# A change to a kernel

A Trainium2 kernel in Tile. Each change is traced through the code before it is run; then its result is given, and at the end why.

## The inputs

From the reference program:

~~~python
D_MODEL = 1024
BATCH = 1
SEQ = 256
DEPTH = 2
GRID_W = 64
CTX_LEN = 256
Q_BLOCK = 128
ROPE_THETA = 10000.0
EPS = 1e-6
NA_HEADS = 4
NA_DH = 64
NA_KH = 8
NA_KW = 16
HY_W = 256
HY_SHORT = 3
HY_BANDS = 16
HY_EMB = 1 + 2 * HY_BANDS
HY_FFN = 64
HY_FAST_DECAY = 0.3
HY_SLOW_DECAY = 1.5
HY_TARGET = 1e-2
GQA_HEADS = 4
GQA_KV = 2
GQA_DH = 64
DIFF_HEADS = 4
DIFF_DH = 32
DIFF_DV = 64
N_BRANCH = 4
BRANCH_W = 256
PEER_HEADS = 8
PEER_NKEYS = 128
PEER_DK = 128
PEER_TOPK = 16
PEER_EXPERTS = PEER_NKEYS * PEER_NKEYS
PEER_CHUNK = 128
NA_W = NA_HEADS * NA_DH
GQA_QW = GQA_HEADS * GQA_DH
GQA_KVW = GQA_KV * GQA_DH
DIFF_QW = DIFF_HEADS * 2 * DIFF_DH
DIFF_VW = DIFF_HEADS * DIFF_DV
_SPLITS = (NA_W, NA_W, NA_W, 3 * HY_W, GQA_QW, GQA_KVW, GQA_KVW, DIFF_QW, DIFF_QW, DIFF_VW, N_BRANCH * D_MODEL)
SPLIT_IDX = tuple(int(s) for s in np.cumsum(_SPLITS)[:-1])
IN_W = int(sum(_SPLITS))
kernel_name = 'hybrid_diffusion_na_hyena_gqa_diff_peer'
~~~

The reference program's inputs, by name, type and shape:

~~~text
x: float32 [1, 256, 1024]
c: float32 [1, 1024]
ctx: float32 [1, 256, 1024]
c_ctx: float32 [1024]
w_mod: float32 [2, 1024, 6144]
b_mod: float32 [2, 6144]
norm1_g: float32 [2, 1024]
norm2_g: float32 [2, 1024]
w_in: float32 [2, 1024, 6912]
na_rpb: float32 [2, 4, 15, 31]
hy_short_w: float32 [2, 3, 768]
hy_short_b: float32 [2, 768]
hy_w1: float32 [2, 33, 64]
hy_b1: float32 [2, 64]
hy_w2: float32 [2, 64, 64]
hy_b2: float32 [2, 64]
hy_w3: float32 [2, 64, 64]
hy_b3: float32 [2, 64]
hy_w4: float32 [2, 64, 512]
hy_freq: float32 [2, 3, 64]
hy_bias: float32 [2, 256]
gqa_qn: float32 [2, 64]
gqa_kn: float32 [2, 64]
diff_lq1: float32 [2, 32]
diff_lk1: float32 [2, 32]
diff_lq2: float32 [2, 32]
diff_lk2: float32 [2, 32]
diff_subln: float32 [2, 64]
w_branch: float32 [2, 4, 256, 1024]
w_out: float32 [2, 1024, 1024]
peer_wq: float32 [2, 1024, 1024]
peer_keys: float32 [2, 8, 2, 128, 64]
peer_u: float32 [2, 16384, 1024]
peer_v: float32 [2, 16384, 1024]
final_g: float32 [1024]
~~~

## The kernel

This version passes the check below. Parts that the changes do not touch are left out, as marked.

~~~python
import math
from contextlib import ExitStack
import numpy as np
import concourse.bass as bass
import concourse.tile as tile
from concourse import mybir
F32 = mybir.dt.float32
F32R = mybir.dt.float32r
U32 = mybir.dt.uint32
I32 = mybir.dt.int32
AF = mybir.ActivationFunctionType
ALU = mybir.AluOpType
AX = mybir.AxisListType
PSUM = bass.MemoryType.PSUM
DRAM = bass.MemoryType.DRAM
P = 128
D = 1024
KD = 8
T = 512
EPS = 1e-6
DEPTH = 2
NU_MOD = 24
NEG = -1e30
TWO_PI = 2.0 * math.pi
C1 = 6.28125
C2 = float(np.float32(TWO_PI - 6.28125))
# ... lines 27 to 32 stand in the diff
CO_C64, CO_S64 = CO_MASK + 256, CO_MASK + 256 + 128
CO_C32, CO_S32 = CO_S64 + 128, CO_S64 + 128 + 64
N_CST = CO_S32 + 64
FO_WIN, FO_ZT, FO_DFT = 0, 1024, 1280
N_FC = FO_DFT + 512
SM_BMOD, SM_G1, SM_G2, SM_FG, SM_SHORT, SM_SUBLN = 0, 48, 56, 64, 72, 96
N_SM = 97
FS_FB, FS_W1, FS_W4 = 0, 6, 6 + 192
# ... lines 41 to 56 stand in the diff
        for i in range(32):
# ... lines 58 to 70 stand in the diff
    c = np.zeros((P, N_CST), f32)
    k = np.zeros((P, N_KEEP), f32)
    x = np.zeros((P, N_FC), f32)
    k[:, CO_ID:CO_ID + 128] = np.eye(P, dtype=f32)
# ... lines 75 to 84 left out
    fwd = np.concatenate([cos, s_nyq], axis=1)
# ... lines 86 to 92 left out
    inv = np.concatenate([ire, iim], axis=0)
# ... lines 94 to 98 left out
    wb = (ww * bands).astype(f32)
# ... lines 100 to 106 left out
    lo = np.clip(col - 8, 0, 48)
# ... lines 108 to 110 left out
    rows, cols = (np.arange(256) // 64).astype(f32), (np.arange(256) % 64).astype(f32)
    for half, oc, os in ((16, CO_C64, CO_S64), (8, CO_C32, CO_S32)):
# ... lines 113 to 119 left out
        c[:, oc:oc + 2 * w4] = np.concatenate(parts_c, 1).reshape(2, P, w4).transpose(1, 0, 2).reshape(P, 2 * w4)
        c[:, os:os + 2 * w4] = np.concatenate(parts_s, 1).reshape(2, P, w4).transpose(1, 0, 2).reshape(P, 2 * w4)
    return k, c, x
def lay_out(i):
    g = {k: np.asarray(v) for k, v in i.items()}
    a = {}
    h = np.concatenate([g['ctx'][0], g['x'][0]], axis=0)
    a['hT'] = h.T.reshape(KD, P, T).transpose(1, 0, 2)
    cc = np.stack([g['c_ctx'], g['c'][0]], axis=1)
    a['cT'] = cc.reshape(KD, P, 2).transpose(1, 0, 2)
    a['cR'] = cc.T
    a['kc'], a['cst'], a['fc'] = constants()
    def cols(w):
        m = w.shape[1] // 128
        return list(w.reshape(KD, P, m, 128).transpose(2, 1, 0, 3).reshape(m, P, 1024))
# ... lines 135 to 150 stand in the diff
            'gate': gates, 'out': cols(g['w_out'][l]), 'wq': cols(g['peer_wq'][l]),
        }
        for k, w in parts.items():
            for m, u in enumerate(w):
                U[l, k, m] = u
        sm = np.zeros((P, N_SM), np.float32)
        sm[:, SM_BMOD:SM_BMOD + 48] = g['b_mod'][l].reshape(48, P).T
        sm[:, SM_G1:SM_G1 + 8] = g['norm1_g'][l].reshape(8, P).T
        sm[:, SM_G2:SM_G2 + 8] = g['norm2_g'][l].reshape(8, P).T
        sm[:, SM_FG:SM_FG + 8] = g['final_g'].reshape(8, P).T
        sw = np.concatenate([g['hy_short_w'][l], g['hy_short_b'][l][None]], axis=0)
        sm[:, SM_SHORT:SM_SHORT + 24] = sw.reshape(4, 6, P).transpose(2, 1, 0).reshape(P, 24)
        sm[:, SM_SUBLN] = np.tile(g['diff_subln'][l], 2)
        SM.append(sm)
        fs = np.zeros((64, N_FS), np.float32)
        fs[:, FS_FB:FS_FB + 3] = g['hy_freq'][l].T
        fs[:, FS_FB + 3:FS_FB + 6] = np.stack([g['hy_b1'][l], g['hy_b2'][l], g['hy_b3'][l]], axis=1)
# ... lines 168 to 170 left out
        fs[:, FS_W4:FS_W4 + 512] = g['hy_w4'][l]
        FS.append(fs)
        RB.append(np.concatenate([g['gqa_qn'][l]] * 4 + [g['gqa_kn'][l]] * 2 + [g['diff_lq1'][l], g['diff_lk1'][l],
# ... lines 174 to 182 stand in the diff
    a['HB'] = np.stack(HB)
    a['keys'] = g['peer_keys'].transpose(0, 2, 4, 1, 3).reshape(DEPTH, P, 1024)
    pad = np.zeros((DEPTH, 4, 15, 127), np.float32)
    pad[..., 48:79] = g['na_rpb'][..., ::-1]
    a['rpb'] = pad
    a['U'] = g['peer_u'].reshape(DEPTH, P, P, KD, P).transpose(0, 2, 4, 3, 1).reshape(DEPTH, P, P, D)
    a['UR'] = g['peer_u'][0]
    a['V'] = g['peer_v'].reshape(DEPTH, P, P, D).transpose(0, 2, 1, 3)
    return {k: np.ascontiguousarray(v) for k, v in a.items()}
def run_all(gen):
    for _ in gen:
        pass
class Filler:
    def __init__(self):
        self.q = []
    def add(self, *gens):
        self.q += gens
    def step(self):
        while self.q:
            try:
                next(self.q[0])
                return True
            except StopIteration:
                self.q.pop(0)
        return False
    def flush(self):
        while self.step():
            pass
    def weave(self, main, per_step):
        due = 0.0
        for _ in main:
            due += per_step
# ... lines 215 to 222 stand in the diff
    keep = ctx.enter_context(tc.tile_pool(name="keep", bufs=1))
    wp = ctx.enter_context(tc.tile_pool(name="wp", bufs=2))
    sml = ctx.enter_context(tc.tile_pool(name="sml", bufs=2))
    psp = ctx.enter_context(tc.tile_pool(name="psp", bufs=1, space=PSUM))
    dr = ctx.enter_context(tc.tile_pool(name="dr", bufs=1, space=DRAM))
    def tap(name, t, c0=0):
        if dbg is not None and name in dbg:
            sp.dma_start(dbg[name][..., c0:], t[..., c0:])
    def mm_tile():
        return psp.tile([P, 512], F32, name="mm", bufs=3)
    def at_tile():
        return psp.tile([P, 512], F32, name="at", bufs=3)
    tick = [0]
    def po_tile():
        tick[0] ^= 1
        return psp.tile([P, 512], F32, name=f"po{tick[0]}")
    order = unit_order()
# ... lines 240 to 258 stand in the diff
            return r
        def split(self, upto):
            while self.split_to < min(upto, len(order)):
# ... lines 262 to 276 stand in the diff
            self.split(self.n + (1 if end else 2))
            if not end:
                self.load(self.n + 3)
            r = self.hl.pop(self.n)
            self.n += 1
            return r
    c0x = ctx.enter_context(ExitStack())
    c0 = c0x.enter_context(tc.tile_pool(name="c0", bufs=1))
    stx = ctx.enter_context(ExitStack())
    start = stx.enter_context(tc.tile_pool(name="start", bufs=1))
    un = Units()
# ... lines 288 to 297 stand in the diff
    s_acc = hT
    ones = keep.tile([P, P], F32, name="ones")
    dve.memset(ones, 1.0)
    epst = keep.tile([P, 1], F32, name="epst")
    dve.memset(epst, EPS)
    act.activation(cT, cT, AF.Silu)
    mods = [keep.tile([P, 48, 2], F32, name=f"mod{l}") for l in range(DEPTH)]
    coefs = [keep.tile([P, 4, KD, 2], F32, name=f"coef{l}") for l in range(DEPTH)]
    SMs = [keep.tile([P, N_SM], F32, name=f"small{l}") for l in range(DEPTH)]
    nh = keep.tile([P, KD, T], F32R, name="nh")
    nl = keep.tile([P, KD, T], F32R, name="nl")
    def transpose(o, i):
        pe.transpose(o, i, ident)
    def mm3(ps, w, x, first, last):
        pe.matmul(ps, w[0], x[0], start=first, stop=False)
        pe.matmul(ps, w[0], x[1], start=False, stop=False)
        pe.matmul(ps, w[1], x[0], start=False, stop=last)
    def rstd_of(dst, raw, inv, m):
        act.activation(dst, raw, AF.Abs_reciprocal_sqrt, bias=epst, scale=inv)
        dve.tensor_scalar(m, raw, inv, EPS, op0=ALU.mult, op1=ALU.add)
# ... lines 318 to 331 stand in the diff
        def sum(self, k):
            pe.matmul(self.ps[:, :self.n], ones, self.sq.pop(k)[:, :self.n], start=(k == 0), stop=(k == KD - 1))
        def result(self):
            n = self.n
            r = self.sqp.tile([P, T], F32, name="n_r", bufs=1)
            rstd_of(r[:, :n], self.ps[:, :n], 1.0 / D, self.sqp.tile([P, T], F32, name="n_t", bufs=1)[:, :n])
            return r
    def norm_apply(r, coef, ia, ib, t0, sqp, tok=None):
        for k in range(KD):
            x = sqp.tile([P, T], F32, name="n_x", bufs=3)
            dve.tensor_tensor(x[:, t0:], hT[:, k, t0:], r[:, :T - t0], op=ALU.mult)
            for s in range(2):
                if 256 * s >= t0:
                    sl = slice(256 * s, 256 * s + 256)
                    act.activation(x[:, sl], x[:, sl], AF.Identity, bias=coef[:, ib, k, s:s + 1],
                                   scale=coef[:, ia, k, s:s + 1])
            if tok is not None:
                if k % 4 == 0:
                    pt = at_tile()
                transpose(pt[:, (k % 4) * 128:(k % 4) * 128 + 128], x[:, :128])
                if k % 4 == 3:
                    act.activation(tok[:, (k - 3) * 128:(k + 1) * 128], pt, AF.Copy)
            act.activation(nh[:, k, t0:], x[:, t0:], AF.Copy)
            dve.tensor_tensor(nl[:, k, t0:], x[:, t0:], nh[:, k, t0:].bitcast(F32), op=ALU.subtract)
    def sine(dst, x, k):
        dve.tensor_scalar(k, x, 1.0 / TWO_PI, MAGIC, op0=ALU.mult, op1=ALU.add)
        dve.tensor_scalar(k, k, MAGIC, None, op0=ALU.subtract)
# ... lines 359 to 361 left out
        act.activation(dst, x, AF.Sin)
    def coef_of(l, u):
        mod, S = mods[l], SMs[l]
        for (o, g, sc, sh) in ((0, SM_G1, 1, 0), (2, SM_G2, 4, 3)):
            if u == 8 * sc + 8:
# ... lines 367 to 398 stand in the diff
    for l in range(DEPTH):
# ... lines 400 to 414 stand in the diff
        q0 = 256 if last else 0
        n = T - q0
        lam_init = 0.8 - 0.6 * math.exp(-0.3 * l)
        S, mod, coef = SMs[l], mods[l], coefs[l]
        with ExitStack() as ex:
            ew = ex.enter_context(tc.tile_pool(name=f"nw{l}", bufs=1))
            if l:
# ... lines 422 to 432 stand in the diff
            un.split(un.n + 1)
            norm_apply(r, coef, 0, 1, 0, ew)
            tap(f"n{l}h", nh.bitcast(F32))
            tap(f"n{l}l", nl.bitcast(F32))
        if l == 0:
            stx.close()
# ... lines 439 to 444 stand in the diff
            cst = mix.tile([P, N_CST], F32, name="cst")
            pool.dma_start(cst, I['cst'])
            spec = mix.tile([P, 5, 256], F32, name="spec")
            def spectra():
                FS, WIN, ZT, hb, fd = k4()[:64, :N_FS], k4(), k1()[:64], k1()[:1], k2()
                pool.dma_start(FS, I['FS'][l])
                pool.dma_start(ZT, I['fc'][:64, FO_ZT:FO_ZT + 256])
                pool.dma_start(WIN, I['fc'][:, FO_WIN:FO_WIN + 1024])
                pool.dma_start(hb, I['HB'][l])
                pool.dma_start(fd, I['fc'][:, FO_DFT:FO_DFT + 512])
                yield
                hs, hx, sk = k1()[:64], k1()[:64], k1()[:64]
# ... lines 457 to 506 left out
            def qk():
                return mix.tile([P, 2, T], F32, name="qk", bufs=4)
            def vt():
                return mix.tile([P, 4, 256], F32, name="v", bufs=3)
            def k4():
                return wk.tile([P, 1024], F32, name="k4", bufs=4)
            def k2():
                return wk.tile([P, 512], F32, name="k2", bufs=6)
            def k1():
                return wk.tile([P, 256], F32, name="k1", bufs=K1)
            LATE, K1 = (2, 8) if l else (2, 5)
            def y_pair():
                return wk.tile([P, 2, T], F32R, name="yh"), wk.tile([P, 2, T], F32R, name="yl")
# ... lines 520 to 523 left out
            def proj_n(ws, tt, ps):
                sl = slice(tt * 128, tt * 128 + 128)
# ... lines 526 to 532 left out
            def proj_na(t):
                for key, t0 in (("q", q0), ("k", 0)):
                    dst = t[key] = qk()
# ... lines 536 to 569 left out
            def proj_gqa(t):
                t["q"], t["k"], t["v"] = qk(), qk(), vt()
                late = []
                for part, nhd in ((0, 4), (1, 2)):
                    dst = t["q"] if part == 0 else t["k"]
                    w = pair('gqa')
                    goff = 0 if part == 0 else 256
                    for tt in range(q0 // 128 if part == 0 else 0, 4):
                        ps = mm_tile()
                        proj_n(w, tt, ps[:, :256])
                        x, sq = k1(), k1()
                        wd = nhd * 64
                        act.activation(x, ps[:, :256], AF.Copy)
                        if part == 1:
                            act.activation(t["v"][:, tt, :128], x[:, 128:], AF.Copy)
                        dve.tensor_tensor(sq[:, :wd], x[:, :wd], x[:, :wd], op=ALU.mult)
# ... lines 586 to 592 stand in the diff
                        if tt >= 2:
                            rope(sq[:, :wd].rearrange("p (h d) -> p h d", d=64), x3, CO_C64, CO_S64, tt - 2, nhd, 16)
                            x = sq
                        if len(late) == LATE:
                            turned(*late.pop(0))
                        late.append((dst, x, tt, nhd // 2))
                        if tt % 2:
                            yield
                for z in late:
                    turned(*z)
                yield
            def proj_diff(t):
# ... lines 605 to 607 left out
                late = []
# ... lines 609 to 652 left out
            def hyena(t, y):
# ... lines 654 to 678 left out
                yh, yl = y["y"] = y_pair()
                for s in range(s0, 2):
                    for c in range(2):
# ... lines 682 to 686 left out
                        sl = slice(s * 256, s * 256 + 256)
# ... lines 688 to 690 left out
            def soft_a(ps, nk, scale, bias=None):
                E = k2()
                st = wk.tile([P, 4], F32, name="at_s", bufs=8)
# ... lines 694 to 717 left out
            def attn(kind, t, y):
                tq, tk, tv = t["q"], t["k"], t["v"]
                yh, yl = y["y"] = y_pair()
                units = [(seg, c, hf, tt) for seg in range(q0 // 256, 2) for c in range(2) for hf in range(2) for tt in range(2)]
                st = {}
# ... lines 723 to 763 left out
                def s3(u):
# ... lines 765 to 774 left out
                    if hf == 1:
                        sl = slice(seg * 256, seg * 256 + 256)
# ... lines 777 to 779 left out
            def diff(t, y):
                dq, dk, dv = t["q"], t["k"], t["v"]
                yh, yl = y["y"] = y_pair()
                units = [(tt, h) for tt in range(q0 // 128, 4) for h in range(4)]
                st = {}
# ... lines 785 to 807 left out
                def s3(u):
                    tt, h = u
                    nk = 256 * (tt // 2 + 1)
                    if h == 0:
                        st["po", tt] = po_tile()
                    po, PT = st["po", tt], st.pop(("PT", u))
# ... lines 814 to 819 left out
                    sq = k1().rearrange("p (h d) -> p h d", d=64)
                    ms = wk.tile([P, 4], F32, name="g_ms")
                    r = wk.tile([P, 4], F32, name="g_r")
# ... lines 823 to 829 stand in the diff
                    tt, h = u
                    if h < 3:
                        return
                    o = st.pop(("o", tt))
                    ps = at_tile()
# ... lines 835 to 838 left out
                    split_to(yh[:, :, tt * 128:(tt + 1) * 128], yl[:, :, tt * 128:(tt + 1) * 128], o2)
                yield from pipeline((s1, s2, s3, s4), units)
            def merge(y, first):
                yh, yl = y["y"]
                for c in range(KD):
                    w = un.next('gate')
                    pg = mm_tile()
                    proj_t(w, pg, q0)
                    sg = k2()
# ... lines 848 to 864 stand in the diff
            def ytap(b, y):
                tap(f"y{l}_{b}h", y["y"][0].bitcast(F32), q0)
                tap(f"y{l}_{b}l", y["y"][1].bitcast(F32), q0)
            fill.add(proj_na(tn))
            fill.weave(spectra(), 0.7)
            fill.flush()
            lam()
            tap(f"naq{l}", tn["q"], q0)
            fill.add(proj_gqa(tg))
            fill.weave(attn("na", tn, ys[0]), 0.35)
            fill.flush()
            tap(f"gq{l}", tg["q"], q0)
            ytap(0, ys[0])
            fill.add(proj_diff(td), merge(ys[0], True))
# ... lines 879 to 897 left out
            up = px.enter_context(tc.tile_pool(name=f"up{l}", bufs=1))
            mtok = None if last else up.tile([P, D], F32, name="mtok")
            with ExitStack() as ex:
                ew = ex.enter_context(tc.tile_pool(name=f"ew2{l}", bufs=2))
                rm = Rms(q0, ew)
                for c in range(KD):
                    w = un.next('out')
                    ps = mm_tile()
                    proj_t(w, ps, q0)
                    if c > 0:
                        rm.sum(c - 1)
                    for s in range(q0 // 256, 2):
                        sl = slice(s * 256, s * 256 + 256)
                        dve.scalar_tensor_tensor(hT[:, c, sl], ps[:, sl], mod[:, 16 + c, s:s + 1], hT[:, c, sl],
                                                 op0=ALU.mult, op1=ALU.add)
# ... lines 913 to 919 stand in the diff
        d0 = q0 + NG * 128
        nd = T - d0
        ND = nd // 128
        NB = nd // 32
        ne, own = NE[l], NE_OWN[l]
        gd = dr.tile([4, NB, P, 32, 32], F32, name=f"gd{l}")
# ... lines 926 to 932 stand in the diff
            return eng.tensor_tensor(lo, r, h.bitcast(F32), op=ALU.subtract)
# ... lines 934 to 941 stand in the diff
            if j >= P:
                return
            w = us.pop(j)
            ps = po_tile()
            for k in range(KD):
                sl = slice(k * 128, k * 128 + 128)
                mm3(ps[:, :nd], (w[0][:, sl], w[1][:, sl]), (nh[:, k, d0:], nl[:, k, d0:]), k == 0, k == KD - 1)
            z = free.pop(0)
# ... lines 950 to 963 left out
        def early(upto):
            while nu[0] < upto:
                u_next()
                yield
        gabuf = up.tile([P, own, nd], F32, name="ga")
        free = list(range(ne))
# ... lines 970 to 980 stand in the diff
                    if e < P:
                        q.append(rows())
                        pool.indirect_dma_start(out=q[-1], out_offset=None, in_=tab,
                                                in_offset=bass.IndirectOffsetOnAxis(ap=gix[:, p, e:e + 1], axis=0))
                    if e < 2:
                        continue
                    e -= 2
                    g = q.pop(0)
                    if p == 0:
                        dve.scalar_tensor_tensor(g, g, 1.0, mtok, op0=ALU.mult, op1=ALU.mult, accum_out=dot[:, e:e + 1])
                    elif e == 0:
                        dve.tensor_scalar(acc, g, dot[:, e:e + 1], None, op0=ALU.mult)
                    else:
                        dve.scalar_tensor_tensor(acc, g, dot[:, e:e + 1], acc, op0=ALU.mult, op1=ALU.add)
                    yield
# ... lines 996 to 1001 stand in the diff
                    transpose(ps[:, k * 128:(k + 1) * 128], acc[:, (4 * h + k) * 128:(4 * h + k + 1) * 128])
                for k in range(4):
                    c = 4 * h + k
                    dve.scalar_tensor_tensor(hT[:, c, :128], ps[:, k * 128:(k + 1) * 128], mod[:, 40 + c, 0:1],
                                             hT[:, c, :128], op0=ALU.mult, op1=ALU.add)
                yield
# ... lines 1008 to 1013 stand in the diff
            iT = tk.tile([P, nd], F32, name="iT")
            jT = tk.tile([P, nd], F32, name="jT")
            gT = tk.tile([P, nd], F32, name="gT")
            KEYS = tk.tile([P, 1024], F32, name="keys")
            pool.dma_start(KEYS, I['keys'][l])
            rep = tk.tile([P, 256], F32, name="rep")
            bits = tk.tile([P, 16], U32, name="bits")
            dve.memset(bits, 15)
            def top16(v, ix, x):
                nn = x.shape[-1]
# ... lines 1024 to 1053 left out
            gp = tx.enter_context(tc.tile_pool(name=f"gp{l}", bufs=2))
# ... lines 1055 to 1057 left out
            def select(i):
# ... lines 1059 to 1075 left out
                sl = gp.tile([P, 2, 8, 16], U32, name="sl", bufs=1)
# ... lines 1077 to 1157 left out
            def both(a, b, na):
                live = True
                for _ in b:
                    for _ in range(na):
                        if live:
                            live = next(a, 0) is None
                    yield
                run_all(a)
# ... lines 1166 to 1168 left out
            def routing():
                first = range(NG, NG + 2)
                for u in range(0, 8, 2):
# ... lines 1172 to 1180 stand in the diff
                for i in range(NG + 1, NT):
                    more = lists((i + 1,), range(8)) if i + 1 < NT else iter(())
                    yield from both(scatter(i - 1, (0,2)), chain(select(i), more), 2)
                end = scatter(NT - 1, (0, 2, 4))
# ... lines 1185 to 1191 stand in the diff
                    yield from select(0)
            for _ in routing():
                fill.step()
            fill.flush()
        with ExitStack() as dx:
            dp = dx.enter_context(tc.tile_pool(name=f"dp{l}", bufs=3))
            accs = [[mm_tile(), at_tile()] for i in range(ND)]
            vs, Ws, G4, vr = {}, {}, {}, {}
            if last:
                fin = dx.enter_context(tc.tile_pool(name="fin", bufs=1))
            def load_v(j):
                if j < P:
                    vr[j] = dp.tile([P, D], F32, name="vr", bufs=2) if j else v0[0]
                    sp.dma_start(vr[j], I['V'][l, j])
# ... lines 1206 to 1210 left out
            def split_v(j):
                if j >= P:
                    return
                if j:
                    h, lo = dp.tile([P, D], F32R, name="vh"), dp.tile([P, D], F32R, name="vl")
                else:
                    h, lo = [x.bitcast(F32R) for x in v0[1:]]
                vs[j] = (h, lo)
                return halves(h, lo, vr.pop(j))
            def gate(j):
                if j >= P:
                    return
                z, ga = gas.pop(j)
                if z < own:
                    free.insert(0, z)
                elif j < 50:
                    free.append(z)
                g = G4[j // 4][:, :, j % 4, :]
                gv = ga.rearrange("p (b t) -> p b t", t=32)
                dve.tensor_tensor(gv, gv, g, op=ALU.mult)
                h = dp.tile([P, nd], F32R, name="Wh", bufs=4)
# ... lines 1232 to 1244 stand in the diff
            load_g(0)
            load_v(1)
            gate(0)
            for j in range(P):
                load_v(j + 2)
                load_g(j + 4)
# ... lines 1251 to 1265 stand in the diff
                    rws = fin.tile([P, 2, D], F32, name="rws")
                    wide = fin.tile([P, 2, P], F32, name="wide", bufs=1)
                    for q in range(2):
                        for hf in range(2):
                            for k in range(4):
                                c = 4 * hf + k
                                col = mod[:, 40 + c, 1:2] if q == 0 else S[:, SM_FG + c:SM_FG + c + 1]
                                dve.tensor_copy(wide[:, k % 2], col.to_broadcast([P, P]))
                                pe.matmul(scr[0][:, k * 128:(k + 1) * 128], wide[:, k % 2], ident, start=True, stop=True)
                                transpose(scr[1][:, k * 128:(k + 1) * 128], hT[:, c, 256 + q * 128:384 + q * 128])
# ... lines 1276 to 1282 stand in the diff
                for i in range(ND):
                    for h in range(2):
                        act.activation(at[i][:, h * 512:(h + 1) * 512], accs[i][h], AF.Copy)
                for c in range(KD):
                    ps = po_tile()
                    for i in range(ND):
                        transpose(ps[:, i * 128:(i + 1) * 128], at[i][:, c * 128:(c + 1) * 128])
                    for s, a, b in ((0, d0, 256), (1, 256, T)):
                        dve.scalar_tensor_tensor(hT[:, c, a:b], ps[:, a - d0:b - d0], mod[:, 40 + c, s:s + 1], hT[:, c, a:b],
                                                 op0=ALU.mult, op1=ALU.add)
            else:
                st = fin.tile([P, 2, 4], F32, name="fst")
                for i in range(2):
                    o = fin.tile([P, D], F32, name="o_out", bufs=2)
                    for h in range(2):
# ... lines 1298 to 1311 stand in the diff
    laid = lay_out(inputs)
    nc = _bacc.Bacc("TRN2", target_bir_lowering=False, num_devices=1)
    arrays, aps = {}, {}
    for name in _INS:
        arrays[f"in_{name}_dram"] = laid[name]
        aps[name] = nc.dram_tensor(f"in_{name}_dram", laid[name].shape, F32, kind="ExternalInput").ap()
    out = nc.dram_tensor("out_0_dram", (1, 256, D), F32, kind="ExternalOutput").ap()
# ... lines 1319 to 1323 left out
~~~

## The check

Each version is built for the chip and then run in the instruction-level simulator with its race detector on. The run must end, and the outputs must be finite and agree with the reference within bounds. A version can fail by a data race, a semaphore race, a deadlock, NaN or inf, wrong values, a read of memory that it has not written, or a refusal by the build. The simulator fills memory that was never written with NaN and refuses most reads of bytes that still belong to an earlier tile. Tile gives a tile its slot at its first write; tiles of one tag take their slots in the order in which the code first writes them, while other ready work may be reordered; a deadlock over slots is found when the kernel is built.

## Change 1, to the kernel above

~~~diff
--- before.py
+++ after.py
@@ -27,6 +27,7 @@
 C3 = float(np.float32(TWO_PI - 6.28125 - float(np.float32(TWO_PI - 6.28125))))
 MAGIC = 12582912.0
 PI_LO = 3.1415925
+RSQRT_BITS = 1597463007.0
 CO_ID, CO_IOTA, N_KEEP = 0, 128, 256
 CO_DFT, CO_IDFT = 0, 1024
 CO_MASK = CO_IDFT + 1024
@@ -41,16 +42,12 @@
 N_FS = FS_W4 + 512
 RB_QK, RB_LAM = 0, 384
 N_RB = 512
-N_MOD, N_MOD1 = 48, 16
-MOD1 = ((0, 8), (8, 32), (32, 40), (40, 48))
+N_MOD, N_MOD1, N_MOD2 = 48, 16, 40
 BRANCHES = (0, 2, 3, 1)
-UW = 1280
+LATE_MOD = [(1, 'modr', u) for u in range(N_MOD)] + [(0, 'modr', u) for u in range(N_MOD2, N_MOD)]
 def unit_order():
-    mod1 = lambda p: [(1, 'mod', u) for u in range(*MOD1[p])]
-    o = [(0, 'mod', u) for u in range(N_MOD1)]
+    o = []
     for l in range(DEPTH):
-        if l:
-            o += mod1(2)
         o += [(l, 'na', i) for i in range(6)]
         o += [(l, 'gqa', i) for i in range(4)]
         o += [(l, 'dif', i) for i in range(6)]
@@ -58,13 +55,12 @@
             if i == 8:
                 o += [(l, 'hyn', i) for i in range(6)]
             o += [(l, 'gate', i)]
-            if l == 0:
+            if l == 0 and N_MOD1 + i < N_MOD2:
                 o += [(0, 'modr', N_MOD1 + i)]
         o += [(l, 'out', i) for i in range(8)]
-        o += mod1(3 if l else 0)
         o += [(l, 'wq', i) for i in range(8)]
         if l == 0:
-            o += mod1(1)
+            o += LATE_MOD
     return o
 def constants():
     f32 = np.float32
@@ -135,16 +131,17 @@
     def rows(w):
         m = w.shape[1] // 256
         return list(w.reshape(2, 4, P, m, 256).transpose(3, 0, 2, 1, 4).reshape(2 * m, P, 1024))
-    U, SM, FS, RB, HB = {}, [], [], [], []
+    U, SM, FS, RB, HB, WB = {}, [], [], [], [], []
     for l in range(DEPTH):
         wi = g['w_in'][l]
         gq = [wi[:, 1536 + 64 * hh:1600 + 64 * hh] for hh in (0, 2, 1, 3)]
-        gates = []
+        gates, wbr = [], []
         for b in BRANCHES:
-            wb = g['w_branch'][l, b].reshape(2, P, 8, 128).transpose(2, 1, 0, 3).reshape(8, P, 256)
-            gates += [np.concatenate(z, axis=1) for z in zip(cols(wi[:, 2816 + D * b:2816 + D * (b + 1)]), wb)]
+            wbr.append(g['w_branch'][l, b].reshape(2, P, 8, 128).transpose(2, 1, 0, 3).reshape(8, P, 256))
+            gates += cols(wi[:, 2816 + D * b:2816 + D * (b + 1)])
+        WB.append(np.concatenate(wbr))
         parts = {
-            'mod': cols(g['w_mod'][l]), 'modr': list(g['w_mod'][l].T.reshape(48, P, D)), 'na': cols(wi[:, 0:512]) + rows(wi[:, 512:768]),
+            'modr': list(g['w_mod'][l].T.reshape(48, P, D)), 'na': cols(wi[:, 0:512]) + rows(wi[:, 512:768]),
             'gqa': rows(np.concatenate(gq + [wi[:, 1792:2048]], axis=1)),
             'dif': rows(np.concatenate([wi[:, 2560:2816], wi[:, 2048:2560]], axis=1)),
             'hyn': cols(np.concatenate([wi[:, 1024:1536], wi[:, 768:1024]], axis=1)),
@@ -174,9 +171,10 @@
                                  g['diff_lq2'][l], g['diff_lk2'][l]]))
         HB.append(g['hy_bias'][l][None])
     order = unit_order()
-    a['W'] = np.zeros((len(order), P, UW), np.float32)
-    for m, k in enumerate(order):
-        a['W'][m, :, :U[k].shape[1]] = U[k]
+    a['W'] = np.stack([U[k] for k in order])
+    a['WB'] = np.stack(WB)
+    m0 = cols(g['w_mod'][0])
+    a['W0'] = np.stack([m0[u] for k in range(0, KD, 2) for u in (k, k + 1, KD + k, KD + k + 1)])
     a['SM'] = np.stack(SM)
     a['FS'] = np.stack(FS)
     a['RB'] = np.stack(RB)
@@ -215,8 +213,9 @@
             while due >= 1.0:
                 self.step()
                 due -= 1.0
-NE_OWN = (5, 20)
-NE = (15, 36)
+NE_OWN = (10, 20)
+NE = (20, 36)
+TAIL = 3
 def body(ctx, tc, I, out, dbg=None):
     nc = tc.nc
     pe, act, dve, pool, sp = nc.tensor, nc.scalar, nc.vector, nc.gpsimd, nc.sync
@@ -240,19 +239,18 @@
     class Units:
         def __init__(self):
             self.n = self.loaded = self.split_to = 0
-            self.raw, self.hl = {}, {}
+            self.raw, self.hl, self.wb = {}, {}, {}
         def load(self, upto):
             while self.loaded < min(upto, len(order)):
                 m = self.loaded
-                w = UW if order[m][1] == 'gate' else 1024
-                if order[m][:2] == (0, 'mod'):
-                    self.raw[m] = start.tile([P, D], F32, name="mw", bufs=8)
-                else:
-                    self.raw[m] = wp.tile([P, UW], F32, name="wraw", bufs=3)[:, :w]
-                sp.dma_start(self.raw[m], I['W'][m][:, :w])
+                self.raw[m] = wp.tile([P, D], F32, name="wraw", bufs=3)
+                sp.dma_start(self.raw[m], I['W'][m])
+                if order[m][1] == 'gate':
+                    self.wb[m] = self.wbp.tile([P, 256], F32, name="wbraw", bufs=3)
+                    sp.dma_start(self.wb[m], I['WB'][order[m][0], order[m][2]])
                 self.loaded += 1
         def plain(self, kind):
-            assert order[self.n][1] == kind and kind[:3] == 'mod'
+            assert order[self.n][1] == kind == 'modr'
             self.load(self.n + 3)
             r = self.raw.pop(self.n)
             self.n += 1
@@ -262,15 +260,20 @@
                 m = self.split_to
                 self.load(m + 1)
                 self.split_to += 1
-                if order[m][1][:3] == 'mod':
+                if order[m][1] == 'modr':
                     continue
                 r = self.raw.pop(m)
-                w = r.shape[-1]
-                h = wp.tile([P, UW], F32R, name="wh", bufs=3)[:, :w]
-                lo = wp.tile([P, UW], F32R, name="wl", bufs=3)[:, :w]
+                h = wp.tile([P, D], F32R, name="wh", bufs=3)
+                lo = wp.tile([P, D], F32R, name="wl", bufs=3)
                 act.activation(h, r, AF.Copy)
                 (pool if order[m][1] == 'wq' else dve).tensor_tensor(lo, r, h.bitcast(F32), op=ALU.subtract)
                 self.hl[m] = (h, lo)
+                if order[m][1] == 'gate':
+                    r = self.wb.pop(m)
+                    h, lo = [self.wbp.tile([P, 256], F32R, name=f"wb{x}", bufs=3) for x in range(2)]
+                    act.activation(h, r, AF.Copy)
+                    dve.tensor_tensor(lo, r, h.bitcast(F32), op=ALU.subtract)
+                    self.hl[m] += (h, lo)
         def next(self, kind):
             assert order[self.n][1] == kind, (order[self.n], kind)
             end = kind == 'wq' and order[self.n][2] == 7
@@ -288,10 +291,14 @@
     fill = Filler()
     cT = keep.tile([P, KD, 2], F32, name="cT")
     sp.dma_start(cT, I['cT'])
-    un.load(1)
+    w0 = {}
+    def load_w0(g):
+        for m in range(4 * g, 4 * g + 4):
+            w0[m] = start.tile([P, D], F32, name="mw", bufs=8)
+            sp.dma_start(w0[m], I['W0'][m])
+    load_w0(0)
     kc = keep.tile([P, N_KEEP], F32, name="kc")
     pool.dma_start(kc, I['kc'])
-    un.load(2)
     ident = kc[:, CO_ID:CO_ID + 128]
     iota = kc[:, CO_IOTA:CO_IOTA + 128]
     hT = keep.tile([P, KD, T], F32, name="hT")
@@ -318,14 +325,25 @@
         dve.tensor_tensor(m, m, dst, op=ALU.mult)
         dve.scalar_tensor_tensor(m, m, -0.5, dst, op0=ALU.mult, op1=ALU.mult)
         dve.scalar_tensor_tensor(dst, m, 1.5, dst, op0=ALU.add, op1=ALU.mult)
+    def rstd_small(dst, raw, inv, m, t):
+        dve.tensor_scalar(m, raw, inv, EPS, op0=ALU.mult, op1=ALU.add)
+        dve.tensor_scalar(t.bitcast(U32), m.bitcast(U32), 1, None, op0=ALU.logical_shift_right)
+        dve.tensor_scalar(dst.bitcast(U32), t.bitcast(U32), -1.0, RSQRT_BITS, op0=ALU.mult, op1=ALU.add)
+        for _ in range(3):
+            dve.tensor_tensor(t, dst, dst, op=ALU.mult)
+            dve.scalar_tensor_tensor(t, t, -0.5, m, op0=ALU.mult, op1=ALU.mult)
+            dve.scalar_tensor_tensor(dst, t, 1.5, dst, op0=ALU.add, op1=ALU.mult)
     def split_to(h, lo, src):
         dve.tensor_copy(h, src)
         dve.tensor_tensor(lo, src, h.bitcast(F32), op=ALU.subtract)
+    def table_for_rstd():
+        act.activation(sml.tile([P, 1], F32, name="early"), epst, AF.Abs_reciprocal_sqrt)
     class Rms:
         def __init__(self, t0, sqp):
             self.t0, self.n, self.sqp, self.k = t0, T - t0, sqp, 0
             self.ps = po_tile()
             self.sq = {}
+            table_for_rstd()
         def square(self, k):
             self.sq[k] = self.sqp.tile([P, T], F32, name="n_sq", bufs=3)
             act.activation(self.sq[k][:, :self.n], hT[:, k, self.t0:], AF.Square)
@@ -367,32 +385,10 @@
                 dve.scalar_tensor_tensor(coefs[l][:, o], mod[:, sc * 8:sc * 8 + 8], 1.0,
                                          S[:, g:g + 8][:, :, None].to_broadcast([P, 8, 2]), op0=ALU.add, op1=ALU.mult)
                 dve.tensor_copy(coefs[l][:, o + 1], mod[:, sh * 8:sh * 8 + 8])
-    def adaln(l, u0, u1):
+    def adaln_row(l, u, w, crow, junk):
         mod, S = mods[l], SMs[l]
-        for u4 in range(u0, u1, 4):
-            ps = mm_tile()
-            m = min(4, u1 - u4)
-            for u in range(u4, u4 + m):
-                w = un.plain('mod')
-                for k in range(KD):
-                    pe.matmul(ps[:2, (u - u4) * 128:(u - u4) * 128 + 128], cT[:, k, :], w[:, k * 128:(k + 1) * 128],
-                              start=(k == 0), stop=(k == KD - 1))
-                if u % 2:
-                    yield
-            row = sml.tile([2, 512], F32, name="row", bufs=2)
-            act.activation(row[:, :m * 128], ps[:2, :m * 128], AF.Copy)
-            pt = mm_tile()
-            for j in range(m):
-                pe.transpose(pt[:, 2 * j:2 * j + 2], row[:, j * 128:(j + 1) * 128], ident[:2, :2])
-            dve.tensor_tensor(mod[:, u4:u4 + m], pt[:, :2 * m].rearrange("p (j s) -> p j s", s=2),
-                              S[:, SM_BMOD + u4:SM_BMOD + u4 + m][:, :, None].to_broadcast([P, m, 2]), op=ALU.add)
-            coef_of(l, u4 + m)
-        yield
-    def adaln_row(l, u, crow, junk):
-        mod, S = mods[l], SMs[l]
-        w = un.plain('modr')
         for s in range(2):
-            dve.scalar_tensor_tensor(w if s else junk, w, 1.0, crow[:, s], op0=ALU.mult, op1=ALU.mult,
+            dve.scalar_tensor_tensor(w if s else junk, w, 1.0, crow[s], op0=ALU.mult, op1=ALU.mult,
                                      accum_out=mod[:, u, s:s + 1])
         dve.tensor_scalar(mod[:, u], mod[:, u], S[:, SM_BMOD + u:SM_BMOD + u + 1], None, op0=ALU.add)
         coef_of(l, u + 1)
@@ -400,15 +396,41 @@
         pool.dma_start(SMs[l], I['SM'][l])
     for k in range(KD):
         sp.dma_start(hT[:, k], I['hT'][:, k])
-        if k % 2:
-            un.load(un.loaded + 1)
-    un.load(N_MOD1 + 2)
+    for g in range(1, 4):
+        load_w0(g)
+        un.load(g)
     crow = c0.tile([P, 2, D], F32, name="crow")
     junk = c0.tile([P, D], F32, name="junk")
     sp.dma_start(crow, bass.AP(tensor=I['cR'].tensor, offset=I['cR'].offset, ap=[[0, P], [D, 2], [1, D]]))
     for s in range(2):
         act.activation(crow[:, s], crow[:, s], AF.Silu)
-    fill.add(adaln(0, 0, N_MOD1))
+    crow_d = dr.tile([P, 2, D], F32, name="crow_d")
+    sp.dma_start(crow_d, crow)
+    def adaln_first():
+        halves = lambda x: x.rearrange("p (a k) s -> p a k s", a=2)
+        S, coef = SMs[0], coefs[0]
+        for g in range(4):
+            ps = mm_tile()
+            for m in range(4):
+                w = w0.pop(4 * g + m)
+                for k in range(KD):
+                    pe.matmul(ps[:2, m * 128:m * 128 + 128], cT[:, k, :], w[:, k * 128:(k + 1) * 128],
+                              start=(k == 0), stop=(k == KD - 1))
+            row = sml.tile([2, 512], F32, name="row", bufs=2)
+            act.activation(row, ps[:2], AF.Copy)
+            pt = at_tile()
+            for m in range(4):
+                pe.transpose(pt[:, 2 * m:2 * m + 2], row[:, m * 128:(m + 1) * 128], ident[:2, :2])
+            v = slice(2 * g, 2 * g + 2)
+            m2 = halves(mods[0][:, :N_MOD1])[:, :, v]
+            dve.tensor_tensor(m2, pt[:, :8].rearrange("p (a k s) -> p a k s", a=2, k=2),
+                              S[:, SM_BMOD:SM_BMOD + 16].rearrange("p (a k) -> p a k", a=2)[:, :, v][..., None].to_broadcast([P, 2, 2, 2]),
+                              op=ALU.add)
+            dve.scalar_tensor_tensor(coef[:, 0, v], m2[:, 1], 1.0, S[:, SM_G1 + 2 * g:SM_G1 + 2 * g + 2][:, :, None].to_broadcast([P, 2, 2]),
+                                     op0=ALU.add, op1=ALU.mult)
+            dve.tensor_copy(coef[:, 1, v], m2[:, 0])
+            yield
+    fill.add(adaln_first())
     h_src = I['hT']
     for l in range(DEPTH):
         last = l == DEPTH - 1
@@ -422,11 +444,9 @@
                 h_src = dr.tile([P, KD, T], F32, name="hspill")
                 sp.dma_start(h_src, hT)
             rm = Rms(0, ew)
-            if l:
-                fill.add(adaln(1, *MOD1[2]))
+            fill.step()
             for k in range(KD):
                 rm.square(k)
-                fill.step()
                 rm.sum(k)
             r = rm.result()
             fill.flush()
@@ -439,6 +459,7 @@
         with ExitStack() as mx:
             mix = mx.enter_context(tc.tile_pool(name=f"mix{l}", bufs=1))
             wk = mx.enter_context(tc.tile_pool(name=f"wk{l}", bufs=2))
+            un.wbp = mix
             R = mix.tile([P, N_RB], F32, name="rows")
             rb = I['RB'][l]
             pool.dma_start(R, bass.AP(tensor=rb.tensor, offset=rb.offset, ap=[[0, P], [1, N_RB]]))
@@ -586,7 +607,7 @@
                         ms = wk.tile([P, 4], F32, name="g_ms")
                         r = wk.tile([P, 4], F32, name="g_r")
                         dve.tensor_reduce(ms[:, :nhd], sq[:, :wd].rearrange("p (h d) -> p h d", d=64), axis=AX.X, op=ALU.add)
-                        rstd_of(r[:, :nhd], ms[:, :nhd], 1.0 / 64, wk.tile([P, 4], F32, name="g_t")[:, :nhd])
+                        rstd_small(r[:, :nhd], ms[:, :nhd], 1.0 / 64, *[wk.tile([P, 4], F32, name=f"g_t{z}")[:, :nhd] for z in range(2)])
                         x3 = x[:, :wd].rearrange("p (h d) -> p h d", d=64)
                         dve.tensor_tensor(x3, x3, r[:, :nhd][:, :, None].to_broadcast([P, nhd, 64]), op=ALU.mult)
                         dve.tensor_tensor(x[:, :wd], x[:, :wd], R[:, goff:goff + wd], op=ALU.mult)
@@ -823,7 +844,7 @@
                     act.activation(o, po[:, :256].rearrange("p (h d) -> p h d", d=64), AF.Copy)
                     dve.tensor_tensor(sq, o, o, op=ALU.mult)
                     dve.tensor_reduce(ms, sq, axis=AX.X, op=ALU.add)
-                    rstd_of(r, ms, 1.0 / 64, wk.tile([P, 4], F32, name="g_t"))
+                    rstd_small(r, ms, 1.0 / 64, *[wk.tile([P, 4], F32, name=f"g_t{z}") for z in range(2)])
                     dve.tensor_tensor(o, o, r[:, :, None].to_broadcast([P, 4, 64]), op=ALU.mult)
                     st["o", tt] = o
                 def s4(u):
@@ -848,17 +869,19 @@
                     act.activation(sg[:, q0:], pg[:, q0:], AF.Sigmoid)
                     pp = mm_tile()
                     for k in range(2):
-                        o = slice(1024 + k * 128, 1152 + k * 128)
-                        mm3(pp[:, q0:], (w[0][:, o], w[1][:, o]), (yh[:, k, q0:], yl[:, k, q0:]), k == 0, k == 1)
+                        o = slice(k * 128, k * 128 + 128)
+                        mm3(pp[:, q0:], (w[2][:, o], w[3][:, o]), (yh[:, k, q0:], yl[:, k, q0:]), k == 0, k == 1)
                     if first:
                         dve.tensor_tensor(s_acc[:, c, q0:], sg[:, q0:], pp[:, q0:], op=ALU.mult)
                     else:
                         dve.tensor_tensor(sg[:, q0:], sg[:, q0:], pp[:, q0:], op=ALU.mult)
                         dve.tensor_tensor(s_acc[:, c, q0:], s_acc[:, c, q0:], sg[:, q0:], op=ALU.add)
-                    if l == 0:
-                        adaln_row(0, mod_next[0], crow, junk)
+                    if order[un.n][1] == 'modr':
+                        adaln_row(0, mod_next[0], un.plain('modr'), (crow[:, 0], crow[:, 1]), junk)
                         mod_next[0] += 1
-                    yield
+                    if c % 2:
+                        yield
+                        yield
             mod_next = [N_MOD1]
             tn, tg, td, th = {}, {}, {}, {}
             ys = [{} for _ in range(4)]
@@ -913,7 +936,6 @@
                     rm.square(c)
                 rm.sum(KD - 1)
                 tap(f"hmid{l}", hT)
-                run_all(adaln(1, *MOD1[3 if last else 0]))
                 norm_apply(rm.result(), coef, 2, 3, q0, ew, mtok)
         NT = n // 128
         NG = 0 if last else 1
@@ -926,7 +948,7 @@
         us, ur, gas = {}, {}, {}
         def load_u(j):
             if j < P:
-                ur[j] = wp.tile([P, UW], F32, name="wraw", bufs=3)[:, :D]
+                ur[j] = wp.tile([P, D], F32, name="wraw", bufs=3)
                 sp.dma_start(ur[j], I['U'][l, j])
         def halves(h, lo, r, eng=dve):
             act.activation(h, r, AF.Copy)
@@ -934,8 +956,8 @@
         def split_u(j):
             if j >= P:
                 return
-            h = wp.tile([P, UW], F32R, name="wh", bufs=3)[:, :D]
-            lo = wp.tile([P, UW], F32R, name="wl", bufs=3)[:, :D]
+            h = wp.tile([P, D], F32R, name="wh", bufs=3)
+            lo = wp.tile([P, D], F32R, name="wl", bufs=3)
             halves(h, lo, ur.pop(j), pool if j < own else dve)
             us[j] = (h, lo)
         def u_mm(j):
@@ -970,11 +992,11 @@
         h2 = dr.tile([P, KD, T], F32, name=f"h2_{l}")
         sp.dma_start(h2, hT)
         hflat = hT.rearrange("p k t -> p (k t)")
+        hT_back = []
         def gather():
             rows = lambda: up.tile([P, D], F32, name="grow", bufs=3)
             gix, gw = gsel
             dot = up.tile([P, P], F32, name="gdot")
-            acc = up.tile([P, D], F32, name="gacc")
             for p, tab in ((0, I['UR']), (1, I['V'][l].rearrange("j i d -> (j i) d"))):
                 q = []
                 for e in range(P + 2):
@@ -996,6 +1018,7 @@
                 if p == 0:
                     act.activation(dot, dot, AF.Gelu)
                     dve.tensor_tensor(dot, dot, gw, op=ALU.mult)
+            assert hT_back
             for h in range(2):
                 ps = po_tile()
                 for k in range(4):
@@ -1008,6 +1031,7 @@
         gsel = None
         if NG:
             gsel = up.tile([P, 2, P], I32, name="gix"), up.tile([P, P], F32, name="gw")
+            acc = up.tile([P, D], F32, name="gacc")
         gath = gather() if NG else iter(())
         with ExitStack() as tx:
             tk = tx.enter_context(tc.tile_pool(name=f"tk{l}", bufs=1))
@@ -1172,9 +1196,6 @@
                     queries(u)
                     queries(u + 1)
                     if u == 6:
-                        if not last:
-                            un.load(un.n + 2)
-                            fill.add(adaln(l + 1, *MOD1[1]))
                         fill.add(early(own))
                     yield from lists(first, (u, u + 1))
                 yield from select(NG)
@@ -1185,7 +1206,7 @@
                 others = lists((0,), range(8)) if NG else iter(())
                 for z, _ in enumerate(end):
                     next(others, 0)
-                    if z == 4:
+                    if z == 8:
                         fill.add(early(ne))
                     yield
                 if NG:
@@ -1232,13 +1253,30 @@
                 lo = dp.tile([P, nd], F32R, name="Wl", bufs=4)
                 halves(h, lo, ga)
                 Ws[j] = (h, lo)
-            def v_mm(j):
-                v, w = vs.pop(j), Ws.pop(j)
-                for i in range(ND):
+            def v_mm(js, i, hs):
+                for j in js:
+                    v, w = vs[j], Ws[j]
                     for a, b in ((0, 0), (0, 1), (1, 0)):
-                        for h in range(2):
+                        for h in hs:
                             pe.matmul(accs[i][h], w[a][:, i * 128:(i + 1) * 128], v[b][:, h * 512:(h + 1) * 512],
                                       start=j == 0 and a + b == 0, stop=j == P - 1 and a == 1)
+            def mod_rows():
+                junk = dp.tile([P, D], F32, name="junk", bufs=1)
+                for s, x in enumerate((mtok, acc)):
+                    sp.dma_start(x, crow_d[:, s])
+                q = []
+                for m in range(len(LATE_MOD) + 2):
+                    if m < len(LATE_MOD):
+                        assert order[un.n] == LATE_MOD[m]
+                        q.append(up.tile([P, D], F32, name="grow", bufs=3))
+                        sp.dma_start(q[-1], I['W'][un.n])
+                        un.n += 1
+                        un.loaded = un.split_to = un.n
+                    if m >= 2:
+                        ml, _, u = LATE_MOD[m - 2]
+                        adaln_row(ml, u, q.pop(0), (mtok, acc), junk)
+                        yield
+            mrows = mod_rows() if not last else iter(())
             v0 = [up.tile([P, D], F32, name="grow", bufs=3) for _ in range(3)]
             load_v(0)
             split_v(0)
@@ -1251,15 +1289,16 @@
                 while nu[0] < min(P, j + own + (ne - own) * max(0, 64 - j) // 64) and free:
                     u_next()
                 gate(j + 1)
-                if j == 100:
+                if j == 80:
                     assert all(z < own for z, _ in gas.values())
                     sp.dma_start(hT[:, :, q0:], h2[:, :, q0:])
+                    hT_back.append(j)
                 late = split_v(j + 1)
-                v_mm(j)
-                if NG and j < P - 1:
-                    with tc.issue_after(late.ins):
-                        for _ in range(3 if j % 4 == 0 else 2):
-                            next(gath, 0)
+                if j < P - TAIL:
+                    for i in range(ND):
+                        v_mm((j,), i, range(2))
+                if last and j == 116:
+                    table_for_rstd()
                 if last and j == 108:
                     scr = [mm_tile(), at_tile()]
                     htok = fin.tile([P, 2, D], F32, name="htok")
@@ -1276,7 +1315,26 @@
                             sl = slice(hf * 512, hf * 512 + 512)
                             act.activation(rws[:, q, sl], scr[0], AF.Copy)
                             act.activation(htok[:, q, sl], scr[1], AF.Copy)
+                if NG and j < P - 1:
+                    with tc.issue_after(late.ins):
+                        for _ in range(2 + (j % 4 > 0)):
+                            if next(gath, 0) is not None:
+                                break
+                        else:
+                            continue
+                        for _ in range(2):
+                            next(mrows, 0)
+            end = range(P - TAIL, P)
+            if last:
+                v_mm(end, 0, range(2))
+                for h in range(2):
+                    v_mm(end, 1, (h,))
+            else:
+                for h in range(2):
+                    for i in range(ND):
+                        v_mm(end, i, (h,))
             run_all(gath)
+            run_all(mrows)
             if not last:
                 un.load(un.n + 2)
                 at = [up.tile([P, D], F32, name="grow", bufs=3) for i in range(ND)]
@@ -1298,14 +1356,17 @@
                         sl = slice(h * 512, h * 512 + 512)
                         dve.tensor_tensor(o[:, sl], accs[i][h], rws[:, 0, sl], op=ALU.mult)
                         dve.tensor_tensor(htok[:, i, sl], htok[:, i, sl], o[:, sl], op=ALU.add)
-                    act.activation(o, htok[:, i], AF.Square, accum_out=st[:, i, 0:1])
+                        act.activation(o[:, sl], htok[:, i, sl], AF.Square, accum_out=st[:, i, h:h + 1])
+                    dve.tensor_tensor(st[:, i, 0:1], st[:, i, 0:1], st[:, i, 1:2], op=ALU.add)
                     rstd_of(st[:, i, 3:4], st[:, i, 0:1], 1.0 / D, st[:, i, 2:3])
-                    dve.scalar_tensor_tensor(o, htok[:, i], st[:, i, 3:4], rws[:, 1], op0=ALU.mult, op1=ALU.mult)
-                    sp.dma_start(out[0, i * 128:(i + 1) * 128, :], o)
+                    for h in range(2):
+                        sl = slice(h * 512, h * 512 + 512)
+                        dve.scalar_tensor_tensor(o[:, sl], htok[:, i, sl], st[:, i, 3:4], rws[:, 1, sl], op0=ALU.mult, op1=ALU.mult)
+                        sp.dma_start(out[0, i * 128:(i + 1) * 128, sl], o[:, sl])
         px.close()
         tap(f"mod{l}", mod)
         tap(f"hout{l}", hT)
-_INS = ['hT', 'cT', 'cR', 'kc', 'cst', 'fc', 'W', 'SM', 'FS', 'RB', 'HB', 'keys', 'rpb', 'U', 'UR', 'V']
+_INS = ['hT', 'cT', 'cR', 'kc', 'cst', 'fc', 'W', 'WB', 'W0', 'SM', 'FS', 'RB', 'HB', 'keys', 'rpb', 'U', 'UR', 'V']
 def kernel(**inputs):
     import concourse.bacc as _bacc
     from concourse.bass_utils import run_bass_kernel_spmd as _run
~~~

### Trace

1. Hunks in order.
- A constant `RSQRT_BITS`.
- `unit_order`: layer 0's first 16 mod units leave for `W0`; `modr` units follow gates only while `N_MOD1 + i < N_MOD2`; `LATE_MOD` follows layer 0's `wq`.
- `lay_out`: `W` stacks 1024-wide units; new `WB`, `W0`.
- `NE`/`NE_OWN` for layer 0 become 20/10; `TAIL = 3`.
- `Units`: tags wraw/wh/wl shrink to [P, D]; new tags wbraw, wb0, wb1 in `mix`.
- Start: `load_w0` on tag mw (8 slots), `crow_d` in DRAM, `adaln_first`.
- New `rstd_small` and `table_for_rstd`; `adaln_row` takes its weights and rows as arguments.
- `merge` uses `w[2]`, `w[3]` and yields twice on odd `c`.
- Gather: `acc` moves out, `hT_back` is asserted.
- V loop: hT restored at j = 80, `v_mm` deferred for the last three j, `mod_rows` added, gather pace changed.
- Final layer: halves instead of whole rows.

2. `W0` and `adaln_first`. Group g holds units (2g, 2g+1, 8+2g, 9+2g). For g = 0, `pt` columns 0..7 are (a, k, s); a = 0 is the shift (mods 0..7), a = 1 the scale (mods 8..15). `m2[:, 1]` plus one times g1 goes to coef 0, and `m2[:, 0]` to coef 1, as `norm_apply(r, coef, 0, 1, ...)` reads them. One group is stepped before the squares and three by `fill.flush()`, which comes before `norm_apply`. Each of the four matmul groups in one bank finishes before the next `start`, so clearing the written-bits costs nothing. The layout agrees.

3. Can the 8 mw slots lock up? Sixteen loads are traced before the matmuls; loads 8..11 need group 0's matmuls, loads 12..15 need group 1's. Those matmuls need cT and mw tiles 0..7, none of which depends on a blocked load. `crow` and its Silu are independent work that may be placed ahead of a blocked load. There is no cycle in the dependencies.

4. Gate weights. `un.wbp = mix` is set when `mix` opens, before any gate can be loaded: 16 na, gqa and dif units come first in each layer. `load(n + 3)` keeps at most three units ahead, matching three wbraw slots; `split(n + 2)` keeps two pairs in wb0/wb1, which have three. `WB` is indexed by (layer, gate number) and stacks the branches in `BRANCHES` order, as the gates are. `mm3` uses columns k·128 of the 256. Bytes added: 9 tiles of 1 KiB in `mix`; removed: 1 KiB from each of 9 wp tiles.

5. `rstd_small`. The shift is on raw bits; the Trainium skill states that logical shifts are exact in the raw-bit mode. The subtraction from `RSQRT_BITS` is in fp32 and rounds to about 128 units, harmless for a seed followed by three Newton steps. All operands are SBUF and DVE-legal. `t`, `m` and `dst` are written before they are read.

6. Ring of `ga` buffers and the restore at j = 80. Layer 0: slots 10..19 lie in hT (10 × 384 = 3840 of 4096 floats). From j = 64 the target is j + 10, so at an allocation at most about 9 are in flight and an owned slot sits at the head of `free`. At j = 80 the pending indices are 82..89, allocated from j = 72 on, all owned. Layer 1 at j = 80 has 82..99 pending; index 82 is allocated at j = 63 with 18 in flight of 20 owned. The assert on `gas` holds.

7. `v_mm` tail. At j = 125, 126, 127 nothing is multiplied, so vh/vl hold three pairs against 3 buffers, and Wh/Wl three against 4. Slot reuse for 127 displaces 124, which was multiplied at its own j. `start` occurs at j = 0 only, and `stop` at j = 127, a = 1, for each bank. This closes.

8. Gather pace. Four iterations make 2 + 3 + 3 + 3 = 11 steps. The two passes yield 256 times: 253 after j = 91, 255 after j = 92, and the 257th call falls in j = 93. That is after 80, so `assert hT_back` holds. The 257th call then executes `dve.scalar_tensor_tensor(hT[:, c, :128], ps[...], mod[:, 40 + c, 0:1], ...)` for c = 0..3, the 258th for c = 4..7. The `continue` in the `else` binds to the j loop, whose body ends there.

9. Who writes `mods[0][:, 40..47]`? `adaln_first` writes 0..15. In layer 0 `merge` calls `adaln_row` only when `order[un.n][1] == 'modr'`; the order has such units for i = 0..23, giving 16..39. The rest are the last eight of `LATE_MOD`, `(0, 'modr', u) for u in range(N_MOD2, N_MOD)`. They run only in `mod_rows`, after 48 rows of layer 1.

10. Could `mod_rows` come first? `mrows` advances only when `next(gath, 0) is not None`, that is, after the gather generator is exhausted, around j = 94 at the earliest; after the loop `run_all(gath)` also precedes `run_all(mrows)`. It also overwrites `mtok` and `acc`, which the gather is still using. So the gather's read of `mod[:, 40 + c, 0:1]` is traced before any write of those columns. A read traced ahead of the write cannot wait for it; the later write waits for the read instead. The bytes belong to a `keep` tile with one buffer, written elsewhere only in columns 0..39. The read finds never-written memory, which the simulator holds as NaN.

11. Remaining places. `mod_rows` begins at `un.n` on LATE_MOD[0]; the copy that `next` loaded ahead at `wq` 6 is simply unused. The grow tag holds three, matching the depth of `q`. The final layer's halves write `st[:, i, 0]` and `[1]` before adding them.

12. Forecast. The ring, tail and loading changes hold. The certain fault on every schedule is the gather's use of layer 0's mod columns 40..47 before anything writes them: the context tokens 0..127 in hT are multiplied by unwritten memory. NaN in the output would be its consequence; the read of never-written bytes comes first.

Verdict before the run: it reads memory that it has not written, or goes out of bounds (chance of passing: 4 in 100).

### Result

The version read memory that it had not written, or went out of bounds.

~~~text
RuntimeError: Attempt to read data for sbuf tensor mod0_93 (id: 15) accessed memory that's uninitialized
~~~

## Trying a fix

Steps 9 and 10: `mod0_93` is layer 0's `mods[0]`. The gather needs columns 40..47 before `mod_rows`, which overwrites `acc`, may start. With `N_MOD2` at 48, the 32 gates write rows 16..47, and layer 1's 48 rows stay late.

~~~diff
--- before.py
+++ after.py
@@ -43,5 +43,5 @@
 RB_QK, RB_LAM = 0, 384
 N_RB = 512
-N_MOD, N_MOD1, N_MOD2 = 48, 16, 40
+N_MOD, N_MOD1, N_MOD2 = 48, 16, 48
 BRANCHES = (0, 2, 3, 1)
 LATE_MOD = [(1, 'modr', u) for u in range(N_MOD)] + [(0, 'modr', u) for u in range(N_MOD2, N_MOD)]
~~~

Every gate of layer 0 is followed by one `modr` unit, and `mod_next` runs from 16 to 47, so all columns are traced as written before the gather reads them. `LATE_MOD` shrinks to layer 1's 48 rows and its assertion still matches the order. No tile is added, and `crow` serves eight more rows. The remaining risk is a fault in layer 1 or in the final values that the stopped run never reached. Chance of passing: 83 in 100.

The patched version passed the check.

The pass bears out that it is enough to trace layer 0's eight rows ahead of the gather's last part, which reads them, and that no fault stood behind the first under this check; the patched version was not run on a chip. The patch cures the fault. It gives up the late computation of those rows, while layer 1's stay late. Alternatively, those rows could be placed before the last part of `gather`, if the second row of `crow_d` went elsewhere than `acc`.

## Why change 1 failed

In straight code, a dependency that Tile draws from the accesses can hold a read back only for a write that is traced before it. The rule comes from the order in which the code traces the accesses. The earlier kernel was protected by its `modr` units, which followed every gate of layer 0.

By the code a chip would be harmed too: it would scale by leftover SBUF bytes and write wrong context tokens (not run).

The trace in hindsight. The forecast was right, and steps 9 and 10 decided it. Step 8's count of gather calls holds.

Two statements are false. Step 6: "allocated from j = 72 on". The target at j = 72 is 82, so the last index there is 81; index 82 comes at j = 73. The conclusion does not depend on it. Step 12 says that the context tokens in hT "are multiplied by unwritten memory"; by the quoted instruction it is the weighted sum of the gathered rows, transposed from `acc` into `ps`, that is multiplied, and the product is added into `hT[:, c, :128]`. Step 6 also rested on left-out lines for "slots 10..19 lie in hT" and for what each `u_next` does.

The first result settles the read of `mod0`. The patched version shares the loading, tail and ring changes, so the check found nothing in them.

To carry over. When a change postpones a write, list every reader of the bytes that it writes and confirm that the write is still traced before the first of them; here `mod_rows` was gated behind the very `gather` that reads its columns.
